# A change to a kernel

A Trainium2 kernel in raw Bass. Each change is traced through the code before it is run; then its result is given, and at the end why.

## The inputs

From the reference program:

~~~python
D_MODEL = 2048
BATCH = 1
SEQ = 512
DEPTH = 1
HEAD_DIM = 128
N_DELTA_HEADS = D_MODEL // (2 * HEAD_DIM)
N_ATTN_HEADS = D_MODEL // (2 * HEAD_DIM)
DELTA_WIDTH = N_DELTA_HEADS * HEAD_DIM
ATTN_WIDTH = N_ATTN_HEADS * HEAD_DIM
MIX_WIDTH = DELTA_WIDTH + ATTN_WIDTH
CONV_WIDTH = 4
CHUNK = 64
DILATED_PATTERNS = ((128, 1), (512, 4), (2048, 16))
ROPE_THETA = 10000.0
D_FF = ((8 * D_MODEL // 3 + 255) // 256) * 256
EPS = 1e-6
PROJ_SIZES = (DELTA_WIDTH, DELTA_WIDTH, DELTA_WIDTH, DELTA_WIDTH, N_DELTA_HEADS, N_DELTA_HEADS,
              ATTN_WIDTH, ATTN_WIDTH, ATTN_WIDTH)
PROJ_WIDTH = int(sum(PROJ_SIZES))
SPLIT_POINTS = tuple(int(s) for s in np.cumsum(PROJ_SIZES)[:-1])
kernel_name = "hybrid_deltanet_dilated_swa_layer"
_drawn_inputs = setup_inputs
def setup_inputs(seed: int = 0) -> dict:
    key = jax.random.key(seed)
    ks = jax.random.split(key, 20)
    f32 = jnp.float32
    x = jax.random.normal(ks[0], (BATCH, SEQ, D_MODEL), f32)
    offset = jax.random.randint(ks[1], (BATCH, 1), 0, 1024, dtype=jnp.int32)
    positions = (offset + jnp.arange(SEQ, dtype=jnp.int32)[None, :]).astype(jnp.int32)
    def gain(k, n):
        return 1.0 + 0.02 * jax.random.normal(k, (DEPTH, n), f32)
    attn_norm_w = gain(ks[2], D_MODEL)
    w_in = jax.random.normal(ks[3], (DEPTH, D_MODEL, PROJ_WIDTH), f32) * D_MODEL ** -0.5
    conv_w = jax.random.normal(ks[4], (DEPTH, CONV_WIDTH, 3 * DELTA_WIDTH), f32) * CONV_WIDTH ** -0.5
    a_log = jnp.log(jax.random.uniform(ks[5], (DEPTH, N_DELTA_HEADS), f32, 1.0, 16.0))
    dt = jnp.exp(jax.random.uniform(ks[6], (DEPTH, N_DELTA_HEADS), f32, np.log(1e-3), np.log(1e-1)))
    dt_bias = dt + jnp.log(-jnp.expm1(-dt))
    delta_out_norm_w = gain(ks[7], HEAD_DIM)
    q_norm_w = gain(ks[8], HEAD_DIM)
    k_norm_w = gain(ks[9], HEAD_DIM)
    attn_out_norm_w = gain(ks[10], HEAD_DIM)
    w_out = jax.random.normal(ks[11], (DEPTH, MIX_WIDTH, D_MODEL), f32) * MIX_WIDTH ** -0.5
    ffn_norm_w = gain(ks[12], D_MODEL)
    w_gate_up = jax.random.normal(ks[13], (DEPTH, D_MODEL, 2 * D_FF), f32) * D_MODEL ** -0.5
    w_down = jax.random.normal(ks[14], (DEPTH, D_FF, D_MODEL), f32) * D_FF ** -0.5
    return {'x': x, 'positions': positions, 'attn_norm_w': attn_norm_w, 'w_in': w_in,
            'conv_w': conv_w, 'a_log': a_log, 'dt_bias': dt_bias,
            'delta_out_norm_w': delta_out_norm_w, 'q_norm_w': q_norm_w, 'k_norm_w': k_norm_w,
            'attn_out_norm_w': attn_out_norm_w, 'w_out': w_out, 'ffn_norm_w': ffn_norm_w,
            'w_gate_up': w_gate_up, 'w_down': w_down}
def setup_inputs(seed=0):
    import zlib
    import numpy as np
    out = dict(_drawn_inputs(seed))
    spreads = {}
    factors = {'delta_out_norm_w': 7.891,
     'q_norm_w': 4.901,
     'k_norm_w': 4.591,
     'attn_out_norm_w': 4.178,
     'ffn_norm_w': 4.8}
    for name, (base, spread) in spreads.items():
        noise = np.random.default_rng([zlib.crc32(name.encode()), seed]).standard_normal(out[name].shape)
        drawn = base * np.exp(spread * noise) if base else spread * noise
        out[name] = __import__('jax').numpy.asarray(drawn.astype(out[name].dtype))
    for name, factor in factors.items():
        out[name] = (out[name] * factor).astype(out[name].dtype)
    return out
~~~

## The kernel

This version passes the check below. Parts that the changes do not touch are left out, as marked.

~~~python
from contextlib import ExitStack
import numpy as np
import concourse.bass as bass
from concourse import mybir
F32 = mybir.dt.float32
F32R = mybir.dt.float32r
I32 = mybir.dt.int32
ACT = mybir.ActivationFunctionType
ALU = mybir.AluOpType
AXX = mybir.AxisListType.X
P = 128
SEQ = 512
TT_N = SEQ // P
DM = 2048
KT = DM // P
HEADS = 8
GW = HEADS * P
CONV = 4
# ... lines 19 to 29 left out
C_ID, C_U, C_SL, C_NM1, C_MQ = 0, P, 2 * P, 3 * P, 4 * P
# ... lines 31 to 34 left out
RING = 4
# ... lines 36 to 42 left out
O_UNITS = 4 * KT
GU_UNITS = 2 * KT // D_KT
DN_UNITS = 4 * FPG
F_UNITS = FPG * GU_UNITS + DN_UNITS
# ... lines 47 to 58 stand in the diff
    c = np.zeros((P, C_END), np.float32)
    i, j = np.arange(P)[:, None], np.arange(P)[None, :]
    c[:, C_ID:C_ID + P] = i == j
    c[:, C_U:C_U + P] = i <= j
    c[:, C_SL:C_SL + P] = i > j
    c[:, C_NM1:C_NM1 + P] = -1.0 * ((i // 2 == j // 2) & (i > j))
    for n, b in enumerate(LEVELS):
        o = C_MQ + n * P
        c[:, o:o + P] = (i // (2 * b) == j // (2 * b)) & ((i // b) % 2 == 0) & ((j // b) % 2 == 1)
    for block in range(TT_N):
        dist = (TT_N - 1 - block) * P + i - j
        count = np.zeros((P, P), np.float32)
        for window, step in DILATED:
            count += (dist >= 0) & (dist <= window) & (dist % step == 0)
# ... lines 73 to 77 left out
def hybrid_layer(nc, x, positions, attn_norm_w, w_in, conv_w, a_log, dt_bias, delta_out_norm_w, q_norm_w,
                 k_norm_w, attn_out_norm_w, w_out, ffn_norm_w, w_gate_up, w_down, cst, out):
    ctx = ExitStack()
    def sb(name, shape, dt=F32, stack=ctx):
        return stack.enter_context(nc.sbuf_tensor(name, shape, dt))
    def sem(name):
        return ctx.enter_context(nc.semaphore(name))
# ... lines 85 to 90 stand in the diff
        big = sb("big", [P, KT * SEQ])
        tok = big[:, :].rearrange("p (t d) -> p t d", t=TT_N)
        mixT = big[:, :].rearrange("p (c s) -> p c s", c=KT)
        raw = [sb(f"raw{i}", [P, UNIT]) for i in range(RING)]
        whi = [sb(f"whi{i}", [P, UNIT], F32R) for i in range(RING)]
        wlo = [sb(f"wlo{i}", [P, UNIT], F32R) for i in range(RING)]
        NROW = CONV * 3 * HEADS + KT
# ... lines 98 to 100 left out
        wqk = sb("wqk", [P, 2, P])
        stat = sb("stat", [P, 32])
        mhalf = sb("mhalf", [P, 32])
        ones = sb("ones", [P, P])
# ... lines 105 to 111 left out
        cs = mb("cs", [P, 2, TT_N, P // 2])
# ... lines 113 to 115 left out
        zs = mb("zs", [P, SEQ])
        y = mb("y", [P, SEQ])
        th = mb("th", [P, SEQ])
# ... lines 119 to 138 left out
        qkv = mb("qkv", [P, TT_N, 3 * P])
        ra = mb("ra", [P, SEQ])
        sm = ra
        rb = mb("rb", [P, SEQ])
        ex = rb
        aT = mb("aT", [P, 2 * SEQ])
        pT = mb("pT", [P, SEQ])
        oa = pT
        ast = mb("ast", [P, 40])
        junk = mb("junk", [P, SEQ])
        wba_hi = mb("wba_hi", [P, KT * 16], F32R)
        wba_lo = mb("wba_lo", [P, KT * 16], F32R)
        wba = y[:, 0:KT * 16]
        prow = th[0:CONV * 24 + KT, 0:P]
        prow2 = th[0:KT + 2, P:2 * P]
        posi = mb("posi", [P, TT_N], I32)
        gt = kbg[:, :].rearrange("p (n c) -> p n c", c=32)
        hb = mb("hb", [P, 2 * HEADS])
        def four(t, w=P):
            return t.rearrange("p (t d) -> p t d", t=TT_N)
        def per_tile(ap4, w=P):
            return ap4.unsqueeze(2).broadcast_to([P, TT_N, w])
        def each_tile(ap, w=P):
            return ap.unsqueeze(1).broadcast_to([P, TT_N, w])
        def const(o, n=P):
# ... lines 164 to 169 stand in the diff
        raw_in = [sem(f"raw_in{i}") for i in range(RING)]
        hi_made = sem("hi_made"); lo_made = sem("lo_made"); unit_used = sem("unit_used")
        consts_in = sem("consts_in"); pool_set = sem("pool_set")
# ... lines 173 to 179 stand in the diff
        rn_ready = sem("rn_ready"); vb_ready = sem("vb_ready"); x_ready = sem("x_ready"); decay = sem("decay")
        kh_ready = sem("kh_ready"); pool_d = sem("pool_d"); khT_ps = sem("khT_ps"); khT_ready = sem("khT_ready")
        kk_ps = sem("kk_ps"); L_ready = sem("L_ready"); ti_ps = sem("ti_ps"); ti_ready = sem("ti_ready")
        q_ps = sem("q_ps"); q_made = sem("q_made"); u_ps = sem("u_ps"); lvl = sem("lvl")
        wT_ps = sem("wT_ps"); wT_ready = sem("wT_ready"); vn_ps = sem("vn_ps"); vn_ready = sem("vn_ready")
# ... lines 185 to 191 stand in the diff
        mhi = sem("mhi"); mlo = sem("mlo"); xr_in = sem("xr_in"); out_ps = sem("out_ps"); res = sem("res")
        ss2 = sem("ss2"); rstd2 = sem("rstd2"); h2 = sem("h2"); turned2 = sem("turned2")
        h2hi = sem("h2hi"); h2lo = sem("h2lo")
        gu_ps = sem("gu_ps"); silu_done = sem("silu_done"); prod = sem("prod"); acthi = sem("acthi"); actlo = sem("actlo")
        dn_ps = sem("dn_ps"); stored = sem("stored")
        mix.close()
        act_hi = sb("act_hi", [P, FPG, SEQ], F32R)
        act_lo = sb("act_lo", [P, FPG, SEQ], F32R)
        gs = sb("gs", [P, SEQ])
        pr = sb("pr", [P, SEQ])
        h2c = sb("h2c", [P, 4, SEQ])
# ... lines 203 to 218 left out
        def lo_part(e, u0, c, n=UNIT):
            e.wait_ge(hi_made, u0 + c + 1)
            e.tensor_tensor(wlo[c % RING][:, 0:n], raw[c % RING][:, 0:n], whi[c % RING][:, 0:n],
                            ALU.subtract).then_inc(lo_made, 1)
# ... lines 223 to 231 left out
        def _(sp):
# ... lines 233 to 240 left out
            def head(h):
# ... lines 242 to 274 left out
        def _(pe):
# ... lines 276 to 288 left out
            pe.transpose(bank[0][:, 0:NROW], prow, ident[0:NROW, 0:NROW]).then_inc(rows_ps, 1)
            pe.transpose(bank[1][:, 0:KT + 2], prow2, ident[0:KT + 2, 0:KT + 2]).then_inc(rows_ps, 1)
            for k in range(KT):
# ... lines 292 to 295 left out
                    pe.wait_ge(in_lo_made, k - 7)
                for t in range(TT_N):
                    o = turn(bank[k % 8][:, t * P:(t + 1) * P], tok[:, t, k * P:(k + 1) * P])
# ... lines 299 to 316 stand in the diff
                return o
            def body(h, first, last):
                d = h - 1
                st = stages(h, d, first)
                u0 = h * H_UNITS
# ... lines 322 to 330 stand in the diff
                                   k == 0, k == KT - 1)
                        if t == TT_N - 1:
                            o.then_inc(unit_used, 1)
                        elif k == KT - 1:
                            o.then_inc(a_ps, 1)
                    run(st, A_STAGES.get(k, []), first)
                for j in range(D_UNITS):
                    c, q = j // 4, j % 4
                    pe.wait_ge(lo_made, u0 + A_UNITS + j + 1)
# ... lines 340 to 355 stand in the diff
                    pe.wait_ge(pT_ready, 4 * d + 4)
                    turns(m5, vT, d_in_ps)
                    pe.wait_ge(hs_ready, d + 1)
                    for t in range(TT_N):
                        g = hs[:, G_ * 4 + t:G_ * 4 + t + 1].broadcast_to([P, P])
                        o = pe.matmul(m6[:, t * P:(t + 1) * P], g, const(C_U), start=True, stop=True)
# ... lines 362 to 366 left out
                def d_khat():
                    pe.wait_ge(kh_ready, d + 1)
                    turns(m4, kh, khT_ps)
                def d_kk():
# ... lines 371 to 375 left out
                def d_ti():
# ... lines 377 to 392 left out
                def d_wt():
# ... lines 394 to 405 left out
                def outputs(t):
                    c = slice(t * P, (t + 1) * P)
                    pe.wait_ge(vn_ready, 4 * d + t + 1)
# ... lines 409 to 411 left out
                    if t < TT_N - 1:
                        pe.matmul(m4[:, 0:P], kdec[:, c], vn[:, :], start=True, stop=True).then_inc(S_ps, 1)
                    else:
                        o.then_inc(o_ps, 1)
                def d_turn():
# ... lines 417 to 428 stand in the diff
                        o.then_inc(aT_ps, 1)
                def a_score(t):
                    pe.wait_ge(aT_ready, 2 * h + 2)
                    if t:
                        pe.wait_ge(sm_ready, 4 * h + t)
                    pe.matmul(bank[2][:, 0:(t + 1) * P], aT[:, t * P:(t + 1) * P], aT[:, SEQ:SEQ + (t + 1) * P],
                              start=True, stop=True).then_inc(s_ps, 1)
                def a_prob(t):
                    pe.wait_ge(p_ready, 4 * h + t + 1)
                    if t:
                        pe.wait_ge(pT_ready, 4 * h + t)
                    elif not first:
                        pe.wait_ge(wT_ready, d + 1)
                    for j in range(t + 1):
                        o = turn(m5[:, j * P:(j + 1) * P], ex[:, j * P:(j + 1) * P])
                    o.then_inc(pT_ps, 1)
                def a_pv(t):
                    pe.wait_ge(pT_ready, 4 * h + t + 1)
                    for j in range(t + 1):
                        o = pe.matmul(bank[3][:, t * P:(t + 1) * P], pT[:, j * P:(j + 1) * P],
                                      qkv[:, j, 2 * P:3 * P], start=(j == 0), stop=(j == t))
# ... lines 450 to 455 stand in the diff
                for t in range(TT_N):
                    st[f"v{t}"] = lambda t=t: new_values(t)
                    st[f"r{t}"] = lambda t=t: outputs(t)
                    st[f"a_score{t}"] = lambda t=t: a_score(t)
                    st[f"a_prob{t}"] = lambda t=t: a_prob(t)
                    st[f"a_pv{t}"] = lambda t=t: a_pv(t)
                return st
# ... lines 463 to 466 left out
            st = stages(HEADS, HEADS - 1, False)
            for names in list(A_STAGES.values()) + list(D_STAGES.values()):
                run(st, [n for n in names if n[0] in "dquvr" or n in ("a_sq", "a_tail")], False)
            for c in range(4):
                for k in range(KT):
# ... lines 472 to 475 left out
                    for t in range(TT_N):
# ... lines 477 to 479 left out
                        hi, lo = whi[u % RING][:, :], wlo[u % RING][:, :]
# ... lines 481 to 495 left out
            def ffn_group(g):
                with pe.Fori(0, FPG) as f:
# ... lines 498 to 500 left out
                    for j in range(GU_UNITS):
                        c, q = j // 4, j % 4
                        pe.wait_ge(lo_made, u0 + j + 1)
                        for kk in range(D_KT):
                            k, w = D_KT * q + kk, slice(kk * P, (kk + 1) * P)
                            hi, lo = whi[j % RING][:, w], wlo[j % RING][:, w]
# ... lines 507 to 510 left out
                for c in range(4):
                    for k in range(FPG):
# ... lines 513 to 516 left out
                        for t in range(TT_N):
# ... lines 518 to 520 left out
                            hi, lo = whi[j % RING][:, :], wlo[j % RING][:, :]
# ... lines 522 to 531 left out
        def _(act):
# ... lines 533 to 539 left out
            for dst_, src_ in ((wqk[:, 0, :], q_norm_w), (wqk[:, 1, :], k_norm_w), (hb[:, 0:HEADS], a_log),
                               (hb[:, HEADS:], dt_bias)):
                act.dma_start(dst_, src_.broadcast_to([P, dst_.shape[-1]])).then_inc(small_in, 16)
# ... lines 543 to 549 left out
            act.activation(wba_hi[:, :], wba, ACT.Copy).then_inc(ba_split, 1)
            act.wait_ge(dve0, DVE_SIN)
            act.activation(cs[:, 1].rearrange("p t n -> p (t n)"), aT[:, 0:256], ACT.Sin).then_inc(act0, 1)
            act.activation(cs[:, 0].rearrange("p t n -> p (t n)"), aT[:, 256:512], ACT.Sin).then_inc(act0, 1)
            act.wait_ge(cols_made, 3)
            for k in range(KT):
                act.wait_ge(turned, k + 1)
                act.activation(in_hi[:, k], bank[k % 8][:, :], ACT.Copy,
                               scale=pcol[:, CONV * 24 + k:CONV * 24 + k + 1]).then_inc(in_hi_made, 1)
            for u in range(AHEAD):
                hi_part(act, 0, u, A_N)
            act.wait_ge(dve0, DVE_DB)
            act.activation(gt[:, 2], gt[:, 0], ACT.Tanh, scale=0.5).then_inc(act0, 1)
            act.wait_ge(dve0, DVE_ABS)
            act.activation(gt[:, 6], gt[:, 5], ACT.Exp, scale=-1.0).then_inc(act0, 1)
            act.wait_ge(act0, 4)
            act.activation(gt[:, 7], gt[:, 6], ACT.Ln, bias=1.0).then_inc(act0, 1)
            act.activation(ast[:, 0:HEADS], hb[:, 0:HEADS], ACT.Exp).then_inc(act0, 1)
            act.wait_ge(dve0, DVE_EXPS)
            act.activation(gt[:, 13], gt[:, 10], ACT.Exp).then_inc(act0, 1)
            act.activation(gt[:, 14], gt[:, 12], ACT.Exp).then_inc(act0, 1)
            act.activation(gt[:, 15], gt[:, 11], ACT.Exp).then_inc(act0, 1)
            def body(h, first, last):
                u0 = h * H_UNITS
                st = stages(h, h - 1, u0, first)
# ... lines 575 to 577 left out
            def stages(h, d, u0, first):
                def d_tokens():
                    act.wait_ge(dproj, 17 * d + 17)
                    act.activation(qsqr[:, :], qT[:, :], ACT.Square).then_inc(qsq, 1)
                    act.wait_ge(d_in_ps, 4 * d + 1)
                    for t in range(TT_N):
                        c = slice(t * P, (t + 1) * P)
                        act.activation(junk[:, c], m4[:, c], ACT.Square, accum_out=dst[:, t:t + 1]).then_inc(kss, 1)
                    act.wait_ge(x_ready, 3 * d + 2)
                    act.activation(L[:, :], L[:, :], ACT.Exp, scale=-1.0).then_inc(decay, 1)
# ... lines 588 to 590 left out
                    act.activation(EGr[:, :], m6[:, :], ACT.Exp).then_inc(decay, 1)
                def a_sq():
                    act.wait_ge(kss, 4 * d + 4)
                    act.wait_ge(oa_ready, d + 1)
                    for t in range(TT_N):
                        c = slice(t * P, (t + 1) * P)
                        act.activation(junk[:, c], oa[:, c], ACT.Square, accum_out=ast[:, t:t + 1]).then_inc(oass, 1)
                def d_khat():
                    act.wait_ge(khT_ps, d + 1)
                    act.activation(khT[:, :], m4[:, :], ACT.Copy).then_inc(khT_ready, 1)
                def d_ti():
                    act.wait_ge(pool_d, 13 * d + 8)
                    act.wait_ge(ti_ps, d + 1)
                    act.activation(TI[:, :], m4[:, :], ACT.Copy).then_inc(ti_ready, 1)
                def d_wt():
                    act.wait_ge(wT_ps, d + 1)
                    act.activation(nwT[:, :], m5[:, :], ACT.Copy, scale=-1.0).then_inc(wT_ready, 1)
                def d_norm():
# ... lines 609 to 614 left out
                def a_evac():
                    if not first:
                        act.wait_ge(pv_ps, 4 * h)
                    for t in range(TT_N):
# ... lines 619 to 622 left out
                        act.activation(qkv[:, t, :], bank[t][:, 0:A_N], ACT.Copy).then_inc(qkv_ready, 1)
                def conv(c):
                    if c < 3:
                        act.wait_ge(dproj, 17 * h + 5 + 5 * c)
                        act.activation(th[:, :], y[:, :], ACT.Tanh).then_inc(tanh_done, 1)
# ... lines 628 to 635 stand in the diff
                def a_score(t):
                    n = (t + 1) * P
                    act.wait_ge(sm_ready, 4 * h + t + 1)
                    if t:
                        act.wait_ge(pT_ps, 4 * h + t)
                    act.activation(ex[:, 0:n], sm[:, 0:n], ACT.Exp, scale=SCALE,
                                   bias=ast[:, 28 + t:29 + t]).then_inc(ex_ready, 1)
                def a_prob(t):
                    n = (t + 1) * P
                    act.wait_ge(pT_ps, 4 * h + t + 1)
                    if t:
                        act.wait_ge(pv_ps, 4 * h + t)
                    elif not first:
                        act.wait_ge(oaT_ps, h)
                    act.activation(pT[:, 0:n], m5[:, 0:n], ACT.Copy).then_inc(pT_ready, 1)
# ... lines 651 to 657 stand in the diff
            body(0, True, False)
            with act.Fori(1, HEADS - 1) as h:
                body(h, False, False)
            body(HEADS - 1, False, True)
            st = stages(HEADS, HEADS - 1, None, False)
            for names in list(A_STAGES.values()) + list(D_STAGES.values()):
                run(st, [n for n in names if n[0] in "dquvr" or n in ("a_sq", "a_tail")], False)
# ... lines 665 to 667 left out
            for k in range(KT):
                act.activation(in_hi[:, k], mixT[:, k], ACT.Copy).then_inc(mhi, 1)
# ... lines 670 to 680 left out
            for k in range(KT):
                act.wait_ge(turned2, k + 1)
                act.activation(in_hi[:, k], bank[k % 8][:, :], ACT.Copy,
                               scale=pcol[:, NROW + k:NROW + k + 1]).then_inc(h2hi, 1)
            def ffn_group(g, last):
                with act.Fori(0, FPG) as f:
                    u0 = U_FFN + g * F_UNITS + f * GU_UNITS
                    F = g * FPG + f
                    for j in range(GU_UNITS):
                        hi_part(act, u0, j + AHEAD)
                        if j == 3:
                            act.wait_ge(unit_used, u0 + 4)
                            act.activation(gs[:, :], bank[0][:, :], ACT.Silu).then_inc(silu_done, 1)
                    act.wait_ge(prod, F + 1)
                    act.activation(act_hi[:, bass.ds(f, 1), :], pr[:, :].unsqueeze(1), ACT.Copy).then_inc(acthi, 1)
# ... lines 696 to 702 left out
        def _(dve):
            def step(ins, done, value):
                ins.then_inc(done, 1)
                dve.wait_ge(done, value)
            n0 = [0]
            def start(ins):
                n0[0] += 1
                step(ins, dve0, n0[0])
# ... lines 711 to 736 left out
            dve.tensor_scalar(pcol[:, 0:96], bank[0][:, 0:96], 0.5, None, ALU.mult).then_inc(cols_made, 1)
            dve.tensor_copy(pcol[:, 96:NROW], bank[0][:, 96:NROW]).then_inc(cols_made, 1)
# ... lines 739 to 744 left out
            dve.tensor_scalar(wqk[:, :, :], wqk[:, :, :], root, None, ALU.mult).then_inc(cols_made, 1)
            dve.wait_ge(ba_split, 1)
            dve.tensor_tensor(wba_lo[:, :], wba, wba_hi[:, :], ALU.subtract).then_inc(ba_split, 1)
            for t in range(TT_N):
                dve.wait_ge(rstd, t + 1)
                dve.tensor_scalar(tok[:, t], tok[:, t], stat[:, 8 + t:9 + t], None, ALU.mult).then_inc(scaled, 1)
            for k in range(KT):
                dve.wait_ge(in_hi_made, k + 1)
                dve.scalar_tensor_tensor(in_lo[:, k], bank[k % 8][:, :], pcol[:, 96 + k:97 + k], in_hi[:, k],
# ... lines 754 to 763 stand in the diff
            start(dve.tensor_tensor(gt[:, 5], gt[:, 4], gt[:, 1], ALU.max))
            dve.wait_ge(act0, 3)
            start(dve.tensor_scalar(gt[:, 3], gt[:, 2], 0.5, 0.5, ALU.mult, ALU.add))
            dve.wait_ge(act0, 6)
            start(dve.scalar_tensor_tensor(gt[:, 8], gt[:, 1], 0.0, gt[:, 7], ALU.max, ALU.add))
# ... lines 769 to 776 stand in the diff
            start(dve.tensor_tensor(gt[:, 6], gt[:, 3], gt[:, 13], ALU.mult))
            for kind, i in ((BETA, 3), (GC, 10), (EG, 13), (BEG, 6), (EKD, 14), (DEC, 15), (G_, 9)):
                start(dve.tensor_copy(sel[:, :, 4 * kind:4 * kind + 4].rearrange("p h t -> p t h"), th_(i)))
            dve.tensor_copy(taps[:, :], pcol[:, 0:12]).then_inc(gates_ready, 1)
            def body(h, first, last):
                u0 = h * H_UNITS
                st = stages(h, h - 1, u0, first)
                for c in range(H_UNITS):
                    ahead(lo_part, dve, u0, c, last)
                    run(st, (A_STAGES.get(c, []) if c < A_UNITS else D_STAGES.get(c - A_UNITS, [])), first)
            def stages(h, d, u0, first):
                def d_tokens():
                    step(dve.tensor_copy(hs[:, :].unsqueeze(1), sel[:, bass.ds(d, 1), :]), hs_ready, d + 1)
                    dve.wait_ge(d_in_ps, 4 * d + 2)
                    dve.tensor_tensor(four(vb[:, :]), four(m5[:, :]), per_tile(gate(BETA)), ALU.mult).then_inc(vb_ready, 1)
# ... lines 792 to 798 left out
                def d_khat():
                    dve.wait_ge(pool_d, 13 * d + 2)
                    dve.tensor_tensor(four(kh[:, :]), four(m4[:, :]), per_tile(dst[:, 16:20]), ALU.mult).then_inc(kh_ready, 1)
                def d_kk():
                    dve.wait_ge(pool_d, 13 * d + 4)
                    dve.wait_ge(kk_ps, 2 * d + 1)
                    dve.tensor_tensor(L[:, :], m5[:, :], L[:, :], ALU.mult).then_inc(L_ready, 1)
                    dve.wait_ge(pool_d, 13 * d + 5)
                    dve.wait_ge(kk_ps, 2 * d + 2)
                    dve.tensor_tensor(QK[:, :], m6[:, :], QK[:, :], ALU.mult).then_inc(L_ready, 1)
# ... lines 809 to 812 left out
                def level_u(i):
                    dve.wait_ge(u_ps, 11 * d + 2 * i + 1)
                    dve.tensor_tensor(TI[:, :], TI[:, :], m6[:, :], ALU.subtract).then_inc(lvl, 1)
# ... lines 816 to 818 left out
                def new_values(t):
                    dve.wait_ge(vn_ps, 4 * d + t + 1)
                    dve.tensor_copy(vn[:, :], m6[:, 0:P]).then_inc(vn_ready, 1)
# ... lines 822 to 831 left out
                def d_norm():
                    dve.wait_ge(o_ps, d + 1)
                    dve.tensor_tensor(four(osb[:, :]), four(m7[:, :]), per_tile(dst[:, 20:24]), ALU.mult).then_inc(o_ready, 1)
                def d_turn():
                    dve.wait_ge(oT_ps, d + 1)
                    step(dve.scalar_tensor_tensor(mixT[:, bass.ds(d, 1), :], m4[:, :].unsqueeze(1), wdo_half[:, :],
                                                  zs[:, :].unsqueeze(1), ALU.mult, ALU.mult), mix_done, d + 1)
                def a_tail():
                    dve.wait_ge(oaT_ps, d + 1)
                    dve.tensor_scalar(mixT[:, bass.ds(d + HEADS, 1), :], m7[:, :].unsqueeze(1),
                                      wao[:, :], None, ALU.mult).then_inc(amix, 1)
                def a_norm():
# ... lines 844 to 870 stand in the diff
                    dve.wait_ge(s_ps, 4 * h + t + 1)
                    step(dve.tensor_tensor(sm[:, 0:n], bank[2][:, 0:n], K[:, o:o + n], ALU.add),
                         s_max, 8 * h + 2 * t + 1)
# ... lines 874 to 880 stand in the diff
                    dve.tensor_tensor_reduce(ex[:, 0:n], ex[:, 0:n], K[:, o:o + n], 1.0, 0.0, ALU.mult, ALU.add,
                                             ast[:, 32 + t:33 + t]).then_inc(p_ready, 1)
                def a_out():
                    dve.wait_ge(p_ready, 4 * h + 4)
                    step(dve.reciprocal(ast[:, 36:40], ast[:, 32:36]), rden, h + 1)
                    dve.wait_ge(pv_ps, 4 * h + 4)
# ... lines 887 to 893 stand in the diff
                for c in range(4):
# ... lines 895 to 902 stand in the diff
                body(h, False, False)
            body(HEADS - 1, False, True)
            st = stages(HEADS, HEADS - 1, None, False)
            for names in list(A_STAGES.values()) + list(D_STAGES.values()):
                run(st, [n for n in names if n[0] in "dquvr" or n in ("a_sq", "a_tail")], False)
            for k in range(KT):
                dve.wait_ge(mhi, k + 1)
                dve.tensor_tensor(in_lo[:, k], mixT[:, k], in_hi[:, k], ALU.subtract).then_inc(mlo, 1)
            for c in range(4):
# ... lines 912 to 915 left out
                for t in range(TT_N):
# ... lines 917 to 921 left out
                    dve.tensor_tensor(o, o, bank[4 * (c % 2) + t][:, :], ALU.add).then_inc(res, 1)
            dve.wait_ge(ss2, 16)
            dve.reduce_sum(stat[:, 16:20], stat[:, 0:16].rearrange("p (t c) -> p t c", t=TT_N), AXX).then_inc(rstd2, 1)
            for k in range(KT):
                dve.wait_ge(h2hi, k + 1)
                dve.scalar_tensor_tensor(in_lo[:, k], bank[k % 8][:, :], pcol[:, NROW + k:NROW + k + 1], in_hi[:, k],
                                         ALU.mult, ALU.subtract).then_inc(h2lo, 1)
            def ffn_group(g, last):
                with dve.Fori(0, FPG) as f:
# ... lines 931 to 936 left out
                    dve.tensor_tensor(pr[:, :], gs[:, :], bank[1][:, :], ALU.mult).then_inc(prod, 1)
                    dve.wait_ge(acthi, F + 1)
                    dve.tensor_tensor(act_lo[:, bass.ds(f, 1), :], pr[:, :].unsqueeze(1), act_hi[:, bass.ds(f, 1), :],
                                      ALU.subtract).then_inc(actlo, 1)
                u0 = U_FFN + g * F_UNITS + FPG * GU_UNITS
                for c in range(4):
# ... lines 943 to 946 left out
                    for t in range(TT_N):
# ... lines 948 to 952 left out
                        dve.tensor_tensor(o, o, bank[4 * ((c + 1) % 2) + t][:, :], ALU.add).then_inc(res, 1)
# ... lines 954 to 958 left out
        def _(pool):
            def step(ins, done, value):
                ins.then_inc(done, 1)
                pool.wait_ge(done, value)
# ... lines 963 to 966 left out
            step(pool.memset(pcount[:, :], float(P)), pool_set, 5)
            n0 = 5
            for t in range(TT_N):
                pool.wait_ge(sumsq, t + 1)
                step(pool.tensor_scalar(stat[:, 4 + t:5 + t], stat[:, t:t + 1], 1.0 / DM, EPS, ALU.mult, ALU.add),
                     pool_set, n0 + t + 1)
                pool.tensor_tensor(stat[:, 8 + t:9 + t], stat[:, 4 + t:5 + t], mhalf[:, 0:1], ALU.pow).then_inc(rstd, 1)
            def body(h, first, last):
                st = stages(h, h - 1, first)
                for c in range(H_UNITS):
                    run(st, (A_STAGES.get(c, []) if c < A_UNITS else D_STAGES.get(c - A_UNITS, [])), first)
            def stages(h, d, first):
# ... lines 979 to 985 stand in the diff
                    one(i + 1, pool.tensor_tensor(out_, tmp, mhalf[:, 0:out_.shape[-1]], ALU.pow))
                def d_tokens():
                    pool.wait_ge(kss, 4 * d + 4)
                    pool.wait_ge(qss, d + 1)
                    rsqrt(dstep, 1, dst[:, 16:24], dst[:, 8:16], dst[:, 0:8], 0)
                    pool.wait_ge(decay, 3 * d + 1)
                    dstep(3, pool.tensor_tensor(four(L[:, :]), four(L[:, :]), each_tile(const(C_SL)), ALU.mult))
                    dstep(4, pool.tensor_tensor(four(L[:, :]), four(L[:, :]), per_tile(gate(BETA)), ALU.mult))
                    pool.wait_ge(decay, 3 * d + 2)
                    dstep(5, pool.tensor_tensor(four(QK[:, :]), four(QK[:, :]), each_tile(const(C_U)), ALU.mult))
                    pool.wait_ge(kh_ready, d + 1)
                    dstep(6, pool.tensor_tensor(four(kbg[:, :]), four(kh[:, :]), per_tile(gate(BEG)), ALU.mult))
                    dstep(7, pool.tensor_tensor(four(kdec[:, :]), four(kh[:, :]), per_tile(gate(EKD)), ALU.mult))
                    pool.wait_ge(decay, 3 * d + 3)
                    dstep(8, pool.tensor_tensor(qd[:, :], qT[:, :], EGr[:, :], ALU.mult))
                def d_kk():
                    pool.wait_ge(khT_ps, d + 1)
                    pool.wait_ge(L_ready, 2 * d + 1)
                    dstep(9, pool.tensor_tensor(four(T[:, :]), four(L[:, :]), each_tile(const(C_NM1)), ALU.mult))
                    dstep(10, pool.tensor_tensor(four(T[:, :]), four(T[:, :]), each_tile(ident), ALU.add))
                def d_norm():
                    pool.wait_ge(oss, 4 * d + 4)
                    rsqrt(dstep, 11, dst[:, 32:36], dst[:, 28:32], dst[:, 24:28], 4)
# ... lines 1009 to 1016 stand in the diff
                        pool.wait_ge(pv_ps, 4 * h)
# ... lines 1018 to 1038 stand in the diff
            body(0, True, False)
            with pool.Fori(1, HEADS - 1) as h:
                body(h, False, False)
            body(HEADS - 1, False, True)
            st = stages(HEADS, HEADS - 1, False)
            for names in list(A_STAGES.values()) + list(D_STAGES.values()):
                run(st, [n for n in names if n[0] in "dquvr" or n in ("a_sq", "a_tail")], False)
            pool.wait_ge(rstd2, 1)
            step(pool.tensor_scalar(stat[:, 20:24], stat[:, 16:20], 1.0 / DM, EPS, ALU.mult, ALU.add), rstd2, 2)
            step(pool.tensor_tensor(stat[:, 24:28], stat[:, 20:24], mhalf[:, 0:4], ALU.pow), rstd2, 3)
# ... lines 1049 to 1069 left out
~~~

## The check

Each version is built for the chip and then run in the instruction-level simulator with its race detector on. The run must end, and the outputs must be finite and agree with the reference within bounds. A version can fail by a data race, a semaphore race, a deadlock, NaN or inf, wrong values, a read of memory that it has not written, or a refusal by the build. The simulator fills memory that was never written with NaN and refuses most reads of bytes that still belong to an earlier tile.

## Change 1, to the kernel above

~~~diff
--- before.py
+++ after.py
@@ -47,12 +47,14 @@
 U_OUT = HEADS * H_UNITS
 U_FFN = U_OUT + O_UNITS
 BETA, GC, EG, BEG, EKD, DEC, G_ = range(7)
-A_STAGES = {0: ["d_tokens", "a_sq"], 3: ["d_khat"], 4: ["d_kk"], 5: ["a_tail"], 6: ["d_ti"], 7: ["q0"],
+A_STAGES = {1: ["cum", "d_tokens", "a_sq"], 3: ["d_khat"], 4: ["d_kk"], 5: ["a_tail"], 6: ["d_ti"], 7: ["q0"],
             8: ["u0"], 9: ["q1"], 10: ["u1"], 11: ["q2"], 12: ["u2"], 13: ["q3"], 14: ["u3"], 15: ["q4", "a_evac"]}
-D_STAGES = {0: ["u4", "a_norm"], 1: ["q5", "a_sum"], 2: ["u5"], 3: ["d_wt", "conv0"], 4: ["v0"],
-            5: ["r0", "a_turn"], 6: ["a_score0", "v1"], 7: ["conv1", "a_prob0", "r1"], 8: ["a_pv0", "a_score1", "v2"],
-            9: ["a_prob1", "r2"], 10: ["a_pv1", "a_score2", "v3"], 11: ["conv2", "a_prob2", "r3"],
-            12: ["a_pv2", "a_score3", "d_norm"], 13: ["a_prob3"], 14: ["a_pv3", "d_turn"], 15: ["a_out", "conv3"]}
+D_STAGES = {0: ["u4", "a_norm"], 1: ["q5", "a_sum"], 2: ["u5", "a_krot"], 3: ["d_wt", "conv0"],
+            4: ["v0", "a_turn", "tanh0"], 5: ["r0", "a_score0", "fin0"], 6: ["v1", "a_mask0"],
+            7: ["r1", "a_prob0", "a_score1", "conv1"], 8: ["v2", "a_pv0", "a_mask1", "tanh1"],
+            9: ["r2", "a_prob1", "a_score2", "fin1"], 10: ["v3", "a_pv1", "a_mask2"],
+            11: ["r3", "a_prob2", "a_score3", "conv2"], 12: ["d_norm", "a_pv2", "a_mask3", "tanh2"],
+            13: ["a_prob3", "fin2"], 14: ["a_pv3", "d_turn"], 15: ["a_out", "conv3"]}
 SMALL = 11
 DVE_SIN, DVE_DB, DVE_ABS, DVE_G, DVE_EXPS, DVE_BEG = 17, 18, 21, 24, 27, 28
 def constants():
@@ -85,6 +87,7 @@
     with ctx:
         bank = [ctx.enter_context(nc.psum_tensor(f"bank{i}", [P, 512], F32)) for i in range(8)]
         m4, m5, m6, m7 = bank[4:]
+        d_bank = bank[0], bank[1], bank[0], m6
         K = sb("K", [P, C_END])
         in_hi = sb("in_hi", [P, KT, SEQ], F32R)
         in_lo = sb("in_lo", [P, KT, SEQ], F32R)
@@ -164,6 +167,20 @@
             return K[:, o:o + n]
         def gate(kind):
             return hs[:, kind * 4:kind * 4 + 4]
+        def a_rn():
+            return ast[:, 16:24].rearrange("p (t c) -> p t c", c=2)
+        def rotate(one, eng, i, X, rn, c, a_, b_):
+            cos = cs[:, 0].unsqueeze(2).broadcast_to([P, TT_N, 2, P // 2])
+            sin = cs[:, 1].unsqueeze(2).broadcast_to([P, TT_N, 2, P // 2])
+            X4 = X.rearrange("p t (a n) -> p t a n", a=2)
+            a4 = a_.rearrange("p (t a n) -> p t a n", t=TT_N, a=2)
+            b4 = b_.rearrange("p (t a n) -> p t a n", t=TT_N, a=2)
+            one(i, eng.tensor_tensor(X, X, rn.broadcast_to([P, TT_N, P]), ALU.mult))
+            one(i + 1, eng.tensor_tensor(X, X, each_tile(wqk[:, c, :]), ALU.mult))
+            one(i + 2, eng.tensor_tensor(a4, X4, cos, ALU.mult))
+            one(i + 3, eng.tensor_tensor(b4, X4, sin, ALU.mult))
+            one(i + 4, eng.tensor_tensor(X4[:, :, 0], a4[:, :, 0], b4[:, :, 1], ALU.subtract))
+            one(i + 5, eng.tensor_tensor(X4[:, :, 1], a4[:, :, 1], b4[:, :, 0], ALU.add))
         ident = const(C_ID)
         conv_tap = lambda tap, c: pcol[:, tap * 24 + c:tap * 24 + c + 1]
         small_in = sem("small_in"); x_in = [sem(f"x_in{t}") for t in range(TT_N)]
@@ -173,7 +190,7 @@
         rows_ps = sem("rows_ps"); cols_made = sem("cols_made")
         sumsq = sem("sumsq"); rstd = sem("rstd"); scaled = sem("scaled"); turned = sem("turned")
         in_hi_made = sem("in_hi_made"); in_lo_made = sem("in_lo_made")
-        ba_split = sem("ba_split"); ba_ps = sem("ba_ps"); act0 = sem("act0"); dve0 = sem("dve0"); cum_ps = sem("cum_ps")
+        ba_split = sem("ba_split"); ba_rows = sem("ba_rows"); ba_ps = sem("ba_ps"); act0 = sem("act0"); dve0 = sem("dve0"); cum_ps = sem("cum_ps")
         gates_ready = sem("gates_ready")
         proj_ps = sem("proj_ps"); conv_done = sem("conv_done"); tanh_done = sem("tanh_done"); dproj = sem("dproj")
         hs_ready = sem("hs_ready"); qsq = sem("qsq"); d_in_ps = sem("d_in_ps"); kss = sem("kss"); qss = sem("qss")
@@ -185,7 +202,7 @@
         S_ps = sem("S_ps"); S_ready = sem("S_ready"); o_ps = sem("o_ps"); o_ready = sem("o_ready"); oss = sem("oss")
         on_ready = sem("on_ready"); oT_ps = sem("oT_ps"); mix_done = sem("mix_done")
         a_ps = sem("a_ps"); qkv_ready = sem("qkv_ready"); a_sq = sem("a_sq"); a_ss = sem("a_ss"); pool_a = sem("pool_a")
-        qk_ready = sem("qk_ready"); aT_ps = sem("aT_ps"); aT_ready = sem("aT_ready"); s_ps = sem("s_ps")
+        krot = sem("krot"); aT_ps = sem("aT_ps"); aT_ready = sem("aT_ready"); s_ps = sem("s_ps")
         s_max = sem("s_max"); sm_ready = sem("sm_ready"); ex_ready = sem("ex_ready"); p_ready = sem("p_ready"); rden = sem("rden")
         pT_ps = sem("pT_ps"); pT_ready = sem("pT_ready"); pv_ps = sem("pv_ps"); oa_ready = sem("oa_ready")
         oass = sem("oass"); oan_ready = sem("oan_ready"); oaT_ps = sem("oaT_ps"); amix = sem("amix")
@@ -299,18 +316,15 @@
                 o.then_inc(turned, 1)
             pe.wait_ge(in_lo_made, KT)
             pe.wait_ge(ba_split, 2)
+            for k in range(KT):
+                for n, (a, b) in enumerate(((in_hi, wba_hi), (in_lo, wba_hi), (in_hi, wba_lo))):
+                    o = pe.matmul(m4[0:16, :], b[:, k * 16:(k + 1) * 16], a[:, k, :],
+                                  start=(k == 0 and n == 0), stop=(k == KT - 1 and n == 2))
+            o.then_inc(ba_ps, 1)
+            pe.wait_ge(ba_rows, 1)
             for t in range(TT_N):
-                for k in range(KT):
-                    for n, (a, b) in enumerate(((in_hi, wba_hi), (in_hi, wba_lo), (in_lo, wba_hi))):
-                        o = pe.matmul(bank[0][:, t * 16:(t + 1) * 16], a[:, k, t * P:(t + 1) * P],
-                                      b[:, k * 16:(k + 1) * 16], start=(k == 0 and n == 0),
-                                      stop=(k == KT - 1 and n == 2))
+                o = pe.transpose(m5[:, t * 16:(t + 1) * 16], ra[0:16, t * P:(t + 1) * P], ident[0:16, 0:16])
             o.then_inc(ba_ps, 1)
-            pe.wait_ge(dve0, DVE_G)
-            pe.wait_ge(pool_set, 5)
-            pe.matmul(bank[1][:, 0:32], const(C_U), gt[:, 9], start=True, stop=True)
-            pe.matmul(bank[1][:, 32:64], ones[:, :], gt[:, 9], start=True, stop=True).then_inc(cum_ps, 1)
-            pe.wait_ge(gates_ready, 1)
             def split3(dst_, pairs, start, stop):
                 for n, (a, b) in enumerate(pairs):
                     o = pe.matmul(dst_, a, b, start=(start and n == 0), stop=(stop and n == 2))
@@ -322,9 +336,12 @@
                 for k in range(A_UNITS):
                     pe.wait_ge(lo_made, u0 + k + 1)
                     for t in range(TT_N):
-                        if k == 0 and not first:
-                            (lambda: pe.wait_ge(dproj, 17 * d + 15), lambda: pe.wait_ge(dproj, 17 * d + 17),
-                             lambda: pe.wait_ge(sm_ready, 4 * d + 4), lambda: pe.wait_ge(oa_ready, d + 1))[t]()
+                        if k == 0 and not first and t == 0:
+                            pe.wait_ge(dproj, 17 * d + 15)
+                        if k == 0 and not first and t == 2:
+                            pe.wait_ge(sm_ready, 4 * d + 4)
+                        if k == 0 and not first and t == 3:
+                            pe.wait_ge(oa_ready, d + 1)
                         c = slice(t * P, (t + 1) * P)
                         hi, lo = whi[k % RING][:, 0:A_N], wlo[k % RING][:, 0:A_N]
                         o = split3(bank[t][:, 0:A_N], ((in_hi[:, k, c], hi), (in_hi[:, k, c], lo), (in_lo[:, k, c], hi)),
@@ -340,16 +357,23 @@
                     if q == 0:
                         if c < 2:
                             pe.wait_ge(qkv_ready, 4 * h + c + 1)
-                        else:
-                            pe.wait_ge(dproj, 17 * h + 5 * (c - 2) + 5)
+                        elif c == 2:
+                            pe.wait_ge(dproj, 17 * h + 5)
+                        elif not first:
+                            pe.wait_ge(vn_ready, 4 * d + 4)
                     for kk in range(D_KT):
                         k, w = D_KT * q + kk, slice(kk * P, (kk + 1) * P)
                         hi, lo = whi[j % RING][:, w], wlo[j % RING][:, w]
-                        o = split3(bank[c % 2][:, :], ((hi, in_hi[:, k]), (hi, in_lo[:, k]), (lo, in_hi[:, k])),
+                        o = split3(d_bank[c][:, :], ((hi, in_hi[:, k]), (hi, in_lo[:, k]), (lo, in_hi[:, k])),
                                    k == 0, k == KT - 1)
                     o.then_inc(unit_used, 1)
                     run(st, D_STAGES.get(j, []), first)
             def stages(h, d, first):
+                def cum():
+                    pe.wait_ge(dve0, DVE_G)
+                    pe.wait_ge(pool_set, 5)
+                    pe.matmul(m6[:, 0:32], const(C_U), gt[:, 9], start=True, stop=True)
+                    pe.matmul(m6[:, 32:64], ones[:, :], gt[:, 9], start=True, stop=True).then_inc(cum_ps, 1)
                 def d_tokens():
                     pe.wait_ge(dproj, 17 * d + 17)
                     turns(m4, kT, d_in_ps)
@@ -417,12 +441,12 @@
                     pe.wait_ge(pool_d, 13 * d + 13)
                     turns(m4, osb, oT_ps)
                 def a_tail():
-                    pe.wait_ge(pool_a, 18 * d + 18)
+                    pe.wait_ge(pool_a, 12 * d + 12)
                     pe.wait_ge(qss, d + 1)
                     turns(m7, oa, oaT_ps)
                 def a_turn():
                     for c, b in ((0, 2), (1, 3)):
-                        pe.wait_ge(pool_a, 18 * h + 9 + 6 * c)
+                        pe.wait_ge((pool_a, krot)[c], (12 * h + 9, 6 * h + 6)[c])
                         pe.wait_ge(qkv_ready, 4 * h + 3 + c)
                         for t in range(TT_N):
                             o = turn(bank[b][:, t * P:(t + 1) * P], qkv[:, t, c * P:(c + 1) * P])
@@ -450,6 +474,8 @@
                     o.then_inc(pv_ps, 1)
                 st = dict(d_tokens=d_tokens, d_khat=d_khat, d_kk=d_kk, d_ti=d_ti, d_wt=d_wt, d_turn=d_turn,
                           a_tail=a_tail, a_turn=a_turn)
+                if first:
+                    st["cum"] = cum
                 for i in range(NL):
                     st[f"q{i}"] = lambda i=i: level_q(i)
                     st[f"u{i}"] = lambda i=i: level_u(i)
@@ -628,8 +654,9 @@
                     else:
                         act.wait_ge(dproj, 17 * h + 16)
                         act.wait_ge(unit_used, u0 + H_UNITS)
-                        act.activation(th[:, :], bank[1][:, :], ACT.Tanh, scale=0.5).then_inc(tanh_done, 1)
+                        act.activation(th[:, :], m6[:, :], ACT.Tanh, scale=0.5).then_inc(tanh_done, 1)
                 def a_turn():
+                    act.wait_ge(krot, 6 * h + 6)
                     for c in range(2):
                         act.wait_ge(aT_ps, 2 * h + c + 1)
                         act.activation(aT[:, c * SEQ:(c + 1) * SEQ], bank[2 + c][:, :], ACT.Copy).then_inc(aT_ready, 1)
@@ -651,7 +678,7 @@
                 st = dict(d_tokens=d_tokens, a_sq=a_sq, d_khat=d_khat, d_ti=d_ti, d_wt=d_wt, d_norm=d_norm,
                           a_evac=a_evac, a_turn=a_turn)
                 for c in range(4):
-                    st[f"conv{c}"] = lambda c=c: conv(c)
+                    st[f"tanh{c}" if c < 3 else "conv3"] = lambda c=c: conv(c)
                     st[f"a_score{c}"] = lambda c=c: a_score(c)
                     st[f"a_prob{c}"] = lambda c=c: a_prob(c)
                 return st
@@ -754,10 +781,12 @@
                                          ALU.mult, ALU.subtract).then_inc(in_lo_made, 1)
             for u in range(AHEAD):
                 lo_part(dve, 0, u, A_N)
-            ba = bank[0][:, 0:64].rearrange("p (t n) -> p t n", t=TT_N)
+            ba = m5[:, 0:64].rearrange("p (t n) -> p t n", t=TT_N)
             def th_(i):
                 return gt[:, i].rearrange("p (t n) -> p t n", t=TT_N)
             dve.wait_ge(ba_ps, 1)
+            dve.tensor_copy(ra[0:16, :], m4[0:16, :]).then_inc(ba_rows, 1)
+            dve.wait_ge(ba_ps, 2)
             start(dve.tensor_copy(th_(0), ba[:, :, 0:HEADS]))
             start(dve.tensor_tensor(th_(1), ba[:, :, HEADS:], each_tile(hb[:, HEADS:], HEADS), ALU.add))
             start(dve.tensor_scalar(gt[:, 4], gt[:, 1], -1.0, None, ALU.mult))
@@ -769,8 +798,8 @@
             start(dve.scalar_tensor_tensor(th_(9), th_(8), -1.0, each_tile(ast[:, 0:HEADS], HEADS), ALU.mult, ALU.mult))
             assert n0[0] == DVE_G
             dve.wait_ge(cum_ps, 1)
-            start(dve.tensor_copy(gt[:, 10], bank[1][:, 0:32]))
-            start(dve.tensor_copy(gt[:, 11], bank[1][:, 32:64]))
+            start(dve.tensor_copy(gt[:, 10], m6[:, 0:32]))
+            start(dve.tensor_copy(gt[:, 11], m6[:, 32:64]))
             start(dve.tensor_tensor(gt[:, 12], gt[:, 11], gt[:, 10], ALU.subtract))
             assert n0[0] == DVE_EXPS
             dve.wait_ge(act0, 9)
@@ -844,27 +873,32 @@
                     tap_cols = pcol[:, 0:96].rearrange("p (n h) -> p n h", h=HEADS)
                     step(dve.tensor_copy(taps[:, :].unsqueeze(2), tap_cols[:, :, bass.ds(h, 1)]), dproj, 17 * h + 1)
                 def a_sum():
-                    dve.wait_ge(pool_a, 18 * h + 1)
+                    dve.wait_ge(pool_a, 12 * h + 1)
                     dve.reduce_sum(ast[:, 0:8], aT[:, :].rearrange("p (g n) -> p g n", g=8), AXX).then_inc(a_ss, 1)
+                def a_krot():
+                    dve.wait_ge(pool_a, 12 * h + 3)
+                    rotate(lambda i, o: step(o, krot, 6 * h + i), dve, 1, qkv[:, :, P:2 * P], a_rn()[:, :, 1:2], 1,
+                           aT[:, 0:SEQ], aT[:, SEQ:])
                 def conv(c):
                     n = 17 * h + 2 + 5 * c
                     if c == 3:
                         dve.wait_ge(tanh_done, 4 * h + 4)
-                        step(dve.scalar_tensor_tensor(zs[:, :], th[:, :], 1.0, bank[1][:, :], ALU.add, ALU.mult),
+                        step(dve.scalar_tensor_tensor(zs[:, :], th[:, :], 1.0, m6[:, :], ALU.add, ALU.mult),
                              dproj, 17 * h + 17)
                         return
-                    b = bank[c % 2]
+                    b = d_bank[c]
                     dve.wait_ge(unit_used, u0 + A_UNITS + 4 * (c + 1))
                     tap = lambda i: taps[:, i * 3 + c:i * 3 + c + 1]
                     step(dve.tensor_scalar(y[:, :], b[:, :], tap(CONV - 1), None, ALU.mult), dproj, n)
                     for s_ in range(1, CONV):
                         step(dve.scalar_tensor_tensor(y[:, s_:], b[:, 0:SEQ - s_], tap(CONV - 1 - s_), y[:, s_:],
                                                       ALU.mult, ALU.add), dproj, n + s_)
+                def fin(c):
                     dve.wait_ge(tanh_done, 4 * h + c + 1)
                     if c == 0 and not first:
                         dve.wait_ge(pool_d, 13 * d + 8)
                     step(dve.scalar_tensor_tensor((qT, kT, vT)[c][:, :], th[:, :], 1.0, y[:, :], ALU.add, ALU.mult),
-                         dproj, n + 4)
+                         dproj, 17 * h + 6 + 5 * c)
                 def a_score(t):
                     n = (t + 1) * P
                     o = C_NEG + (TT_N - 1 - t) * P
@@ -874,7 +908,7 @@
                     step(dve.reduce_max(ast[:, 24 + t:25 + t], sm[:, 0:n], AXX), s_max, 8 * h + 2 * t + 2)
                     dve.tensor_scalar(ast[:, 28 + t:29 + t], ast[:, 24 + t:25 + t], -SCALE, None,
                                       ALU.mult).then_inc(sm_ready, 1)
-                def a_prob(t):
+                def a_mask(t):
                     n = (t + 1) * P
                     o = C_CNT + (TT_N - 1 - t) * P
                     dve.wait_ge(ex_ready, 4 * h + t + 1)
@@ -887,7 +921,7 @@
                     dve.tensor_tensor(four(oa[:, :]), four(bank[3][:, :]), per_tile(ast[:, 36:40]),
                                       ALU.mult).then_inc(oa_ready, 1)
                 st = dict(d_tokens=d_tokens, d_khat=d_khat, d_kk=d_kk, d_norm=d_norm, d_turn=d_turn, a_tail=a_tail,
-                          a_norm=a_norm, a_sum=a_sum, a_out=a_out)
+                          a_norm=a_norm, a_sum=a_sum, a_krot=a_krot, a_out=a_out)
                 for i in range(NL):
                     st[f"q{i}"] = lambda i=i: level_q(i)
                     st[f"u{i}"] = lambda i=i: level_u(i)
@@ -895,8 +929,9 @@
                     st[f"v{c}"] = lambda c=c: new_values(c)
                     st[f"r{c}"] = lambda c=c: outputs(c)
                     st[f"conv{c}"] = lambda c=c: conv(c)
+                    st[f"fin{c}"] = lambda c=c: fin(c)
                     st[f"a_score{c}"] = lambda c=c: a_score(c)
-                    st[f"a_prob{c}"] = lambda c=c: a_prob(c)
+                    st[f"a_mask{c}"] = lambda c=c: a_mask(c)
                 return st
             body(0, True, False)
             with dve.Fori(1, HEADS - 1) as h:
@@ -979,7 +1014,7 @@
                 def dstep(i, ins):
                     step(ins, pool_d, 13 * d + i)
                 def astep(head, i, ins):
-                    step(ins, pool_a, 18 * head + i)
+                    step(ins, pool_a, 12 * head + i)
                 def rsqrt(one, i, out_, tmp, in_, first_eps):
                     n = out_.shape[-1]
                     one(i, pool.tensor_tensor(tmp, in_, epsr[:, first_eps:first_eps + n], ALU.add))
@@ -1009,8 +1044,8 @@
                     dstep(13, pool.tensor_tensor(four(osb[:, :]), four(osb[:, :]), per_tile(dst[:, 32:36]), ALU.mult))
                 def a_sq():
                     pool.wait_ge(oass, 4 * d + 4)
-                    rsqrt(lambda i, o: astep(d, i, o), 16, ast[:, 8:12], ast[:, 4:8], ast[:, 0:4], 4)
-                    astep(d, 18, pool.tensor_tensor(four(oa[:, :]), four(oa[:, :]), per_tile(ast[:, 8:12]), ALU.mult))
+                    rsqrt(lambda i, o: astep(d, i, o), 10, ast[:, 8:12], ast[:, 4:8], ast[:, 0:4], 4)
+                    astep(d, 12, pool.tensor_tensor(four(oa[:, :]), four(oa[:, :]), per_tile(ast[:, 8:12]), ALU.mult))
                 def a_norm():
                     pool.wait_ge(qkv_ready, 4 * h + 4)
                     if not first:
@@ -1018,21 +1053,7 @@
                     astep(h, 1, pool.tensor_tensor(four(aT[:, :]), qkv[:, :, 0:2 * P], qkv[:, :, 0:2 * P], ALU.mult))
                     pool.wait_ge(a_ss, h + 1)
                     rsqrt(lambda i, o: astep(h, i, o), 2, ast[:, 16:24], ast[:, 8:16], ast[:, 0:8], 4)
-                    cos = cs[:, 0].unsqueeze(2).broadcast_to([P, TT_N, 2, P // 2])
-                    sin = cs[:, 1].unsqueeze(2).broadcast_to([P, TT_N, 2, P // 2])
-                    a4 = ra[:, :].rearrange("p (t a n) -> p t a n", t=TT_N, a=2)
-                    b4 = rb[:, :].rearrange("p (t a n) -> p t a n", t=TT_N, a=2)
-                    rn = ast[:, 16:24].rearrange("p (t c) -> p t c", c=2)
-                    for c in range(2):
-                        X = qkv[:, :, c * P:(c + 1) * P]
-                        X4 = X.rearrange("p t (a n) -> p t a n", a=2)
-                        i = 4 + 6 * c
-                        astep(h, i, pool.tensor_tensor(X, X, rn[:, :, c:c + 1].broadcast_to([P, TT_N, P]), ALU.mult))
-                        astep(h, i + 1, pool.tensor_tensor(X, X, each_tile(wqk[:, c, :]), ALU.mult))
-                        astep(h, i + 2, pool.tensor_tensor(a4, X4, cos, ALU.mult))
-                        astep(h, i + 3, pool.tensor_tensor(b4, X4, sin, ALU.mult))
-                        astep(h, i + 4, pool.tensor_tensor(X4[:, :, 0], a4[:, :, 0], b4[:, :, 1], ALU.subtract))
-                        astep(h, i + 5, pool.tensor_tensor(X4[:, :, 1], a4[:, :, 1], b4[:, :, 0], ALU.add))
+                    rotate(lambda i, o: astep(h, i, o), pool, 4, qkv[:, :, 0:P], a_rn()[:, :, 0:1], 0, ra[:, :], rb[:, :])
                 return dict(d_tokens=d_tokens, d_kk=d_kk, d_norm=d_norm, a_sq=a_sq, a_norm=a_norm)
             pool.wait_ge(act0, 2)
             pool.wait_ge(gates_ready, 1)
~~~

### Trace

1. Hunks in order.
- Schedules: `d_tokens` and `a_sq` move from A0 to A1. New names are `cum`, `a_krot`, `tanh*`, `fin*` and `a_mask*`.
- `d_bank = bank[0], bank[1], bank[0], m6`.
- `a_rn` and `rotate` become shared helpers.
- Semaphores: `ba_rows` and `krot` are added, `qk_ready` dropped.
- PE preamble: the beta/alpha projection goes to `m4[0:16]`, then through `ra` to `m5`. `cum` uses `m6`, and the wait on `gates_ready` goes.
- PE A unit: the t=1 wait goes. D units: banks and waits change.
- `pool_a` stride goes from 18 to 12, in PE, DVE and Pool.
- ACT: `m6` for the last tanh, and a `krot` wait in `a_turn`.
- DVE: `ba` staging, `a_krot`, `conv` split into `conv` and `fin`, `a_mask`.
- Pool: only the q rotation remains.

2. Projection shapes. `pe.matmul(m4[0:16, :], b[:, k*16:(k+1)*16], a[:, k, :])` has a 128x16 stationary and a 128x512 moving operand, so the output is 16x512, one full bank. The pairs are hi·hi, lo·hi and hi·lo, the same three products as before. Start falls at k=0,n=0 and stop at k=15,n=2. Each transpose takes `ra[0:16, t*P:(t+1)*P]` with a 16x16 identity and gives 128x16 at column 16t of `m5`. That matches `ba = m5[:, 0:64]` viewed as (t n).

3. Is `m4` or `m5` still being read at that point? PE waits `in_lo_made` KT. The DVE read of `bank[k % 8]` for each k follows ACT's `in_hi_made`, so all eight banks are drained. `ra` is written by DVE after `ba_ps` 1 and read by PE after `ba_rows` 1. DVE reads `m5` after `ba_ps` 2. The second `ba_ps` increment can only follow `ba_rows`, so no foreign increment meets the first wait. Pool's first write of `ra` comes after `gates_ready`, which DVE gives after `ba_ps` 2.

4. Can `cum` inside the first body deadlock? PE does units 0 and 1, needing `lo_made` 1 and 2, then waits `dve0` DVE_G. DVE issues `lo_part` for `range(AHEAD)` before its gate work and reaches DVE_G without `cum_ps`. ACT likewise makes its AHEAD hi parts first. This needs AHEAD of at least 2, and its value is in left-out lines; the ring of 4 does not contradict it. Unit 2 may need DVE's body, but PE has issued `cum` by then. DVE then passes `cum_ps` 1 and copies `m6`. `run` is left out; `cum` is in the dictionary only for the first head, and its initial letter is outside the "dquvr" filter.

5. Does dropping PE's `gates_ready` expose anything? The A units write banks 0 to 3, while the gate data now sits in banks 5 and 6. `m6` is next written by head 0, D unit j=12, whose `lo_made` wait is met by a DVE instruction after the stepped copies from `m6`. `gt[:, 9]` aliases `kbg`; Pool first writes `kbg` in head 1, after chains that include `gates_ready`.

6. `dproj` count for head h: taps 1; conv0 2..5; fin0 6; conv1 7..10; fin1 11; conv2 12..15; fin2 16; conv3 17. The DVE slots are 0, 3, 5, 7, 9, 11, 13 and 15, so the order is monotone. `fin` increments to `17*h + 6 + 5*c`: 6, 11, 16. ACT's tanh c waits 5, 10, 15, and conv3 waits 16. `y` is rewritten by conv1 only after fin0, which waited `tanh_done`. ACT rewrites `th` at tanh1 only after 10, past fin0's read. The `pool_d` 13d+8 guard still precedes the write of `qT`.

7. D banks. c=0 and c=1 wait `qkv_ready` 4h+1 and 4h+2. c=2 reuses bank 0 and waits `dproj` 17h+5, the last conv0 read. c=3 goes into `m6`: for h=0 step 5 covers it; for h=3, d=2, it waits `vn_ready` 12, DVE's copy of `m6[:, 0:P]` for t=3. Level u5 on `m6` is at D2, earlier. The printed later stages use `m4`, `m5`, `m7`, bank 2 and bank 3.

8. Next head's A unit, t=0, waits 17d+15, the end of conv2 on bank 0. Is t=1 now unguarded on bank 1? Its last reader is conv1, ending at 17d+10, which the t=0 wait already exceeds. t=2 and t=3 keep `sm_ready` and `oa_ready`. `m6` is next written in `d_tokens` after `dproj` 17d+17, which includes conv3; conv3 waited `tanh_done` 4d+4, so ACT's read is over too.

9. Rotation split. Pool squares into `aT` at step 1, DVE sums, and Pool finishes rsqrt at steps 2 and 3. DVE `a_krot` waits 12h+3, then rotates k with `aT` halves as scratch. Pool steps 4 to 9 rotate q with `ra` and `rb`. The q and k columns are disjoint: 0:128 against 128:256 of each 384. `a_sum`'s read of `aT` is finished since 12h+3 follows `a_ss`. For h=2, `krot` runs 13..18 and PE waits 18; `pool_a` runs 25..33 and PE waits 33. `a_sq` steps 10..12 match `12*d + 12`.

10. Does ACT's transposed write of `aT` collide with DVE scratch? ACT first waits `krot` 6h+6, which closes the c=0 half; c=1 also follows. The previous head's PE reads of `aT` finished before Pool's `pv_ps` 4h wait. `cs` was made under `act0` 2, and DVE has waited `act0` 9. `wqk` was written by DVE itself and its visibility could be doubted, but DVE is strict FIFO as the Trainium skill's "PSUM — Partial Sum Buffer" says, and many stepped later instructions lie between.

11. DVE operands: `X` is [P,4,128], `rn` broadcasts from [P,4,1], and cos/sin are [P,4,2,64] with a zero step, the same TENSOR_TENSOR patterns in SBUF. All start at partition 0, so the two-input quadrant hazard of "VectorE: DVE Perf Modes" is absent. Each rotate instruction is stepped, which meets that page's warning about read-after-write on one engine.

12. Deadlock over the D slots. D4: PE `a_turn` needs Pool and D2 `krot`; ACT evacuates, then tanh0 needs D3 conv0. D5: scores; ACT exp; fin0. D6: `a_mask0` needs `ex_ready` from D5. D7: PE `a_prob0` needs `p_ready` from D6, then `a_score1`; ACT copies `pT` and runs exp. D8: mask and tanh1 need D7 results; D9 fin1 needs tanh1. D11: `a_score3` before conv2. D12: `a_mask3` needs D11's exp, and tanh2 needs D11's conv2. PE j=12 needs D10's v3. D13: fin2. D15: conv3 needs unit 16, already issued. Apart from Pool's wait on `a_ss` in D0, which DVE meets in D1 once Pool's step 1 is done, these waits point to the same or an earlier slot, with consistent order inside slots. `sm` at t+1 is rewritten after the mask waited `ex_ready` for t.

13. Moving `d_tokens` one unit later delays its writes, to `hs`, `m4`, `m5`, `m6` among others; khat still follows at A3. `zs` is read at D14 and rewritten at D15. The tail filter still selects all delta stages and none of the new ones.

14. Nothing found fails. The riskiest new access is the D c=3 product in `m6`, closed by `vn_ready` 4d+4 before it and `dproj` 17d+17 after. The unprinted AHEAD and `run` leave some doubt. The forecast is that the check passes.

Verdict before the run: it passes the check (chance of passing: 85 in 100).

### Result

The version passed the check.

## Why change 1 passed

A near version deadlocked:

~~~text
DeadlockException: Deadlock detected!
simulate(): machine quiescent with 39 timeline(s) still parked — deadlock:
  core 0 I-1851: parked on SemWait { wait: SyncWait { sync_type: semaphore, id: 133, ant_name: Some("hs_ready"), wait_mode: sem_ge_reg, wait_value: None, wait_reg: Some("PE_PE___fori_1788_i_snap_1791") }, receive_overhead_ns: 29 }
  core 0 I-5466: parked on SemWait { wait: SyncWait { sync_type: semaphore, id: 136, ant_name: Some("kss"), wait_mode: sem_ge_reg, wait_value: None, wait_reg: Some("Activation_tmp_5463") }, receive_overhead_ns: 4 }
[cut]
~~~

From that version to this one:

~~~diff
--- before.py
+++ after.py
@@ -48,5 +48,5 @@
 U_FFN = U_OUT + O_UNITS
 BETA, GC, EG, BEG, EKD, DEC, G_ = range(7)
-A_STAGES = {0: ["a_sq"], 1: ["cum", "d_tokens"], 3: ["d_khat"], 4: ["d_kk"], 5: ["a_tail"], 6: ["d_ti"], 7: ["q0"],
+A_STAGES = {1: ["cum", "d_tokens", "a_sq"], 3: ["d_khat"], 4: ["d_kk"], 5: ["a_tail"], 6: ["d_ti"], 7: ["q0"],
             8: ["u0"], 9: ["q1"], 10: ["u1"], 11: ["q2"], 12: ["u2"], 13: ["q3"], 14: ["u3"], 15: ["q4", "a_evac"]}
 D_STAGES = {0: ["u4", "a_norm"], 1: ["q5", "a_sum"], 2: ["u5", "a_krot"], 3: ["d_wt", "conv0"],
~~~

The change most easily breaks in the schedule table. Within one ACT body, `d_tokens` runs four squares ending in `.then_inc(kss, 1)`, and `a_sq` begins with `act.wait_ge(kss, 4 * d + 4)`. ACT therefore feeds its own wait, and `d_tokens` must be issued first.

The near version had `0: ["a_sq"], 1: ["cum", "d_tokens"]`. In the first looped head (h=1, d=0), ACT would wait at A0 for `kss` to reach 4 while the only printed increments stood at its own A1. That matches `Activation_tmp_5463` parked on `kss`. PE, parked on `hs_ready`, likely had reached its `d_tokens`. DVE supplies `hs_ready` in its own `d_tokens`, and was likely held at a `hi_made` wait because ACT made no more hi parts; DVE's line is not among those shown.

The passing version writes `1: ["cum", "d_tokens", "a_sq"]`, and the tail walks the same lists in the same order. The original kernel was protected by `0: ["d_tokens", "a_sq"]`. The deciding rule comes from the code: one engine's stream cannot pass a wait whose increments it issues later.

The reused banks are also ordered: `vn_ready` at 4d+4 precedes the new product in `m6`, and `dproj` at 17d+17 precedes its next overwrite.

On a chip. No chip run of this version is shown, and a pass in the simulator leaves that open.

The trace in hindsight. The forecast was right. The decision rested on steps 6 to 9 and 12, whose counts recompute: `dproj` 2..17, `krot` 13..18 and `pool_a` 25..33 for h=2. Step 13 covered the decisive table entry too thinly: it treated the move of `d_tokens` as a delay of writes and never matched ACT's `kss` increments with the `kss` wait in `a_sq`. Step 12 walked only the D slots. Step 4 rested on the unprinted `AHEAD` and `run`, and step 14 said so; the pass settles both for this build in the simulator.

To carry over. When a stage table is reordered, check for each engine that a stage which waits on a semaphore stands after the stage of that same engine which increments it, in every list that is walked, including the tail.
